# A change to a kernel

A Trainium2 kernel in raw Bass. Each change is traced through the code before it is run; then its result is given, and at the end why.

## The inputs

From the reference program:

~~~python
D_MODEL = 1024
BATCH = 1
SEQ = 256
DEPTH = 1
M_HEADS = 4
M_HEAD_DIM = 128
M_WIDTH = M_HEADS * M_HEAD_DIM
M_CONV = 4
M_CHUNK = 64
A_HEADS = 8
A_HEAD_DIM = 64
A_WIDTH = A_HEADS * A_HEAD_DIM
MOBA_BLOCK = 256
MOBA_TOPK = 3
Q_BLOCK = 64
ROPE_THETA = 10000.0
D_FF = ((8 * D_MODEL + 3 * 256 - 1) // (3 * 256)) * 256
N_MOD = 6
IN_SPLITS = (M_WIDTH, M_WIDTH, M_WIDTH, M_WIDTH, M_HEADS, M_HEADS, A_WIDTH, A_WIDTH, A_WIDTH, D_MODEL, D_MODEL)
D_IN = 4 * M_WIDTH + 2 * M_HEADS + 3 * A_WIDTH + 2 * D_MODEL
F_GATE_OFFSET = 4 * M_WIDTH + M_HEADS
RMS_EPS = 1e-6
DEPTH_2 = 2
N_MEM = 256
EPS = 1e-6
A_WIDTH_2 = 512
CONV_WIDTH = 3
POOL_WINDOWS = (2, 4, 8, 16)
POOL_GROUP = 128
B_WIDTH = 512
C_HEADS = 8
C_LATENT = 128
C_HEAD_DIM = 64
IDX_HEADS = 8
IDX_DIM = 64
DSA_TOPK_MAX = 256
Q_BLOCK_2 = 128
REL_BUCKETS = 32
REL_MAX_DIST = 128
D_HEADS = 4
D_KEY = 128
D_VAL = 128
CHUNK = 64
X_HEADS = 4
X_HEAD_DIM = 256
N_KEYS = 128
N_EXPERTS = 16384
PEER_HEADS = 8
PEER_TOPK = 16
def setup_inputs(seed=0):
    out = dict(first_inputs(seed))
    for name, value in second_inputs(seed + 1).items():
        if name != "x":
            out[name + "_2"] = value
    return out
def setup_inputs(seed=0):
    import zlib
    import numpy as np
    out = dict(_drawn_inputs(seed))
    spreads = {}
    factors = {'norm1_g': 7.333,
     'norm2_g': 4.44,
     'conv_b': 8.0,
     'm_norm_g': 7.896,
     'even_pool_scale_2': 3.864,
     'odd_kv_norm_2': 8.0,
     'odd_hg_norm_2': 8.0,
     'mem_norm_2': 8.0,
     'xattn_norm_2': 8.0,
     'peer_norm_2': 5.382,
     'final_norm_2': 2.826}
    for name, (base, spread) in spreads.items():
        noise = np.random.default_rng([zlib.crc32(name.encode()), seed]).standard_normal(out[name].shape)
        drawn = base * np.exp(spread * noise) if base else spread * noise
        out[name] = jnp.asarray(drawn.astype(out[name].dtype))
    for name, factor in factors.items():
        out[name] = (out[name] * factor).astype(out[name].dtype)
    return out
~~~

## The kernel

This version passes the check below. Parts that the changes do not touch are left out, as marked.

~~~python
from contextlib import ExitStack
import numpy as np
import concourse.bass as bass
from concourse import mybir
ALU = mybir.AluOpType
ACT = mybir.ActivationFunctionType
AXX = mybir.AxisListType.X
F32 = mybir.dt.float32
U32 = mybir.dt.uint32
I32 = mybir.dt.int32
F32R = mybir.dt.float32r
P = 128
S = 256
NT = S // P
D = 1024
KD = D // P
BLK = 512
EPS = 1e-6
NEG = -1e30
REMOVED = -3e38
MH, MDH, MW = 4, 128, 512
AH, ADH, AW = 8, 64, 512
DFF = 2816
NF = DFF // P
CH, CR, CDH = 8, 128, 64
IH, IDH = 8, 64
TOPK = 64
# ... lines 28 to 30 left out
PH, NK, PK = 8, 128, 16
# ... lines 32 to 34 left out
PARTS = 4
PW = 4096 // PARTS
RAW_RING, SPLIT_RING = 6, 3
# ... lines 38 to 47 left out
CONST = {}
# ... lines 49 to 61 left out
class Plan:
    def __init__(self):
        self.first, self.fills = {}, []
        self.marks, self.taken = 0, {"vector": 0, "scalar": 0}
    def add(self, stage, n=1, taker="vector", marks=None):
        self.first[stage] = len(self.fills), self.marks
# ... lines 68 to 71 left out
    def mark(self, stage, i=0):
        return self.fills[self.first[stage][0] + i][0]
    def bank(self, stage, i=0):
        return (self.first[stage][0] + i) % 8
    def before(self, stage, i=0):
        n = self.first[stage][0] + i - 8
        return self.fills[n][1:] if n >= 0 else None
    def took(self, stage, i=0):
# ... lines 80 to 85 left out
def units_of(plan, name, n, between={}):
# ... lines 87 to 96 left out
def make_plan():
# ... lines 98 to 129 left out
    for l in range(2):
# ... lines 131 to 163 left out
        for n in range(PH // 2):
            p.add(f"p_q{l}{n}", 2, taker="scalar")
            p.add(f"p_s{l}{n}")
            p.add(f"p_r{l}{n}", taker="scalar")
        if l == 0:
            p.add("x_k1", 4)
            p.add("x_v1", 4)
# ... lines 171 to 173 left out
def tiles_in_order():
    t = [("ada", i) for i in range(4)]
    t += [("z_qk", 1), ("z_qk", 3)] + [("z_n", 2 * i + 1) for i in range(5)]
    t += [(f"ada{i}", 0) for i in range(4, 12)]
    for c in range(2):
        t += [("merge", 8 * c + 1), ("merge", 8 * c + 3), ("merge", 8 * c + 7)]
    t += [("w_out", 1), ("w_out", 3)] + [(f"ff_u{i}", 0) for i in range(NF // 2)]
    t += [("down", i) for i in range(6)] + [("x_k0", 1), ("x_k0", 3), ("x_v0", 1), ("x_v0", 3)]
    t += [("e_z", 2 * i + 1) for i in range(4)] + [("e_out", 1), ("e_out", 3)]
    for l in range(2):
        if l:
            t += [("o_ik", 0), ("o_hf", 1), ("o_hi", 1), ("o_hg", 1), ("o_hq", 1), ("o_iq", 1), ("o_ql", 1), ("o_ql", 3)]
            t += [("o_out", 1), ("o_out", 3)]
        t += [(f"x_q{l}", 1), (f"x_q{l}", 3)]
        t += [(f"x_o{l}", 1), (f"x_o{l}", 3)]
        t += [(f"p_q{l}{n}", 1) for n in range(PH // 2)]
        if l == 0:
# ... lines 191 to 197 stand in the diff
    tile_no = {}
    for n, (stage, _) in enumerate(tiles):
        tile_no.setdefault(stage, n)
    with ExitStack() as ctx:
        def sb(name, shape, dt=F32):
            return ctx.enter_context(nc.sbuf_tensor(name, shape, dt))
        def sem(name):
            return ctx.enter_context(nc.semaphore(name))
        X = sb("X", [P, NT, D])
        H = sb("H", [P, NT, D])
        HT_hi = sb("HT_hi", [P, KD, S], F32R)
        HT_lo = sb("HT_lo", [P, KD, S], F32R)
        W = sb("W", [P, RAW_RING, PW])
        W_hi = sb("W_hi", [P, SPLIT_RING, PW], F32R)
        W_lo = sb("W_lo", [P, SPLIT_RING, PW], F32R)
# ... lines 213 to 220 left out
        banks = ctx.enter_context(nc.psum_tensor("banks", [P, 8, 512], F32))
        bias_scratch = nc.dram_tensor("bias_scratch", [8, 2 * S], F32).ap()
        def area(at, *shape):
            n = int(np.prod(shape))
            v = arena[:, at:at + n]
            if len(shape) == 1:
                return v
            names = "abc"[:len(shape)]
            return v.rearrange(f"p ({' '.join(names)}) -> p {' '.join(names)}", **dict(zip(names[1:], shape[1:])))
        def stat(at, *shape):
            n = int(np.prod(shape))
            v = st[:, at:at + n]
            if len(shape) == 1:
                return v
            names = "abc"[:len(shape)]
            return v.rearrange(f"p ({' '.join(names)}) -> p {' '.join(names)}", **dict(zip(names[1:], shape[1:])))
# ... lines 237 to 241 left out
        causal = named_cols(const, CONST, "causal").rearrange("p (t s) -> p t s", t=NT)
# ... lines 243 to 261 left out
        fT = area(8712, NF, S)
        silu_g = area(14344, 2, 512)
        memT = area(0, KD, S)
        e_z = area(2048, 16, S)
# ... lines 266 to 270 left out
        e_yT = area(10856, 8, S)
# ... lines 272 to 320 left out
        o_mask = area(19216, NT, S)
        o_score = area(19728, NT, S)
        o_work = area(20240, NT, S)
# ... lines 324 to 331 left out
        pe_filled = sem("pe_filled")
# ... lines 333 to 338 left out
        def S_(name):
            if name not in named:
                named[name] = sem(name)
            return named[name]
        class Steps:
# ... lines 344 to 350 left out
            def overlap(self, ins):
                n = self.count[id(self.own)] = self.count.get(id(self.own), 0) + 1
                ins.then_inc(self.own, 1)
                if n > 1:
                    self.eng.wait_ge(self.own, n - 1)
            def all(self):
                self.eng.wait_ge(self.own, self.count[id(self.own)])
# ... lines 358 to 363 left out
        def filled(eng, stage, i=0):
            eng.wait_ge(pe_filled, plan.mark(stage, i))
            return banks[:, plan.bank(stage, i), :]
        def after(eng, stage, i=0):
            who, n = plan.took(stage, i)
            eng.wait_ge(took[who], n)
        used, n_signals = [], 0
        for n, (stage, i) in enumerate(tiles):
            if stage == "ada":
                used.append([("ada_summed", PARTS * n + part + 1) for part in range(PARTS)])
                continue
            last = plan.first["down"][1] + i + 1 if stage == "down" else plan.mark(stage, i)
            if stage == "merge" and i % 8 == 7:
                used.append([(None, last - 1)] * 2 + [(None, last)] * 2)
                continue
            with_signal = 1 if (stage, i) == ("down", 5) else PARTS - 1
            used.append([("part_used", n_signals + part + 1) if part < with_signal else (None, last) for part in range(PARTS)])
            n_signals += with_signal
        split = [n for n, (stage, i) in enumerate(tiles) if is_split(stage, i)]
        def wait_used(eng, n, part):
            name, count = used[n][part]
            eng.wait_ge(S_(name) if name else pe_filled, count)
        def wait_landed(eng, n, part):
            slot, turn = (PARTS * n + part) % RAW_RING, (PARTS * n + part) // RAW_RING
            eng.wait_ge(part_landed[slot], 16 * (turn + 1))
            return W[:, slot, :]
        def parts_before(n):
            return PARTS * split.index(n)
        def used_before(layer, phase):
            v_phases, u_phases = 2 * layer + phase // 2, 2 * layer + (phase + 1) // 2
# ... lines 394 to 396 left out
        def _(sp):
            sp.dma_start(X[:], io["x"].rearrange("b (t p) d -> p (b t) d", p=P)).then_inc(S_("x_in"), 16)
            sp.dma_start(const[:], io["const"]).then_inc(S_("const_in"), 16)
            for m in range(PARTS * len(tiles)):
                if m >= RAW_RING:
                    n, part = divmod(m - RAW_RING, PARTS)
                    if n in split:
# ... lines 404 to 411 stand in the diff
            sp.wait_ge(S_("final_ready"), NT)
            sp.dma_start(io["out"].rearrange("b (t p) d -> p (b t) d", p=P), H[:]).then_inc(S_("out_written"), 16)
            sp.wait_ge(S_("out_written"), 16)
        @block.gpsimd
        def _(po):
            def row(dst, name, at=0, n=None):
# ... lines 418 to 423 left out
            po.wait_ge(S_("ada_summed"), 3 * PARTS)
            po.dma_start(small[:], io["small"]).then_inc(S_("small_in"), 16)
            row(b_rows, "gate_b", 0, 8 + 5 * BLK).then_inc(S_("b_rows_in"), 16)
# ... lines 427 to 432 left out
            def low(stage, i=None):
                first = tile_no[stage]
                count = sum(st == stage for st, _ in tiles) if i is None else 1
                for n in range(first + (i or 0), first + (i or 0) + count):
                    assert parts_before(n) == lows[0]
                    for part in range(PARTS):
                        slot = lows[0] % SPLIT_RING
                        lows[0] += 1
                        po.wait_ge(S_("hi_made"), lows[0])
                        po.tensor_tensor(W_lo[:, slot, :], W[:, (PARTS * n + part) % RAW_RING, :],
                                         W_hi[:, slot, :].bitcast(F32), ALU.subtract).then_inc(S_("lo_made"), 1)
            low("z_qk")
            low("z_n")
            po.wait_ge(S_("m_row_free"), 1)
            row(m_row, "m_norm").then_inc(S_("m_row_in"), 16)
            def load_gain(n):
                po.wait_ge(S_("h_ready"), NT * (n - 1))
                row(gain[:, n % 2, :], "norm", n * D, D).then_inc(S_(f"gain_in{n % 2}"), 16)
            po.wait_ge(pe_filled, plan.mark("ada11"))
            load_gain(2)
            for i in (0, 1, 3, 4):
                low("merge", i)
            low("w_out", 0)
            po.wait_ge(pe_filled, plan.mark("merge", 15))
            po.dma_start(mem_in, io["mem"].rearrange("b (t p) d -> p (b t) d", p=P)).then_inc(S_("mem_in"), 16)
            low("w_out", 1)
            low("ff_u0")
            load_gain(3)
            for i in range(1, NF // 2):
# ... lines 462 to 472 stand in the diff
            def gathers(layer):
                for phase in range(2 * NT):
                    table = io[("u", "v")[phase % 2] + str(layer)]
                    t = phase // 2
                    by_v, by_pe = used_before(layer, phase)
                    n = (layer * 2 * NT + phase) * STEPS
                    pairs = (NT * layer + t) * (PH // 2)
                    if phase % 2 == 0:
                        po.wait_ge(S_("eid_ready"), pairs + 1)
                    def half_step(i, half, first):
# ... lines 483 to 485 left out
                        if not first:
# ... lines 487 to 498 left out
                    if phase % 2 == 0:
                        po.wait_ge(S_("eid_ready"), pairs + PH // 2)
# ... lines 501 to 503 left out
                                po.wait_ge(rows_used["tensor"], i * PE_ROWS + (by_pe - PE_ROWS + PE_ROWS // 2 * (half + 1)))
                                po.wait_ge(rows_used["vector"], i * 2 + (by_v - 2 + half + 1))
                            else:
                                po.wait_ge(rows_used["vector"], i * RING + (by_v - RING + HALF * (half + 1)))
                            half_step(i, half, False)
            def low_cross(layer):
# ... lines 510 to 521 stand in the diff
            row(h_row, "hg_norm").then_inc(S_("odd_in"), 16)
            row(kv_row, "kv_norm").then_inc(S_("odd_in"), 16)
            po.dma_start(h_mask.rearrange("p a b -> p (a b)"), io["masks"]).then_inc(S_("odd_in"), 16)
            for name in ("hf", "hi", "hg", "hq", "iq", "ql"):
                low(f"o_{name}")
            po.wait_ge(S_("hgrn_done"), 1)
            po.wait_ge(S_("scratch_written"), 16)
            for t in range(NT):
                src = bass.AP(tensor=bias_scratch.tensor, offset=P * (1 - t), ap=[[1, P], [2 * S, 8], [1, S]])
                po.dma_start(hankel[:, t, :].rearrange("p (h s) -> p h s", h=8), src).then_inc(S_("hankel_in"), 16)
            load_gain(9)
# ... lines 533 to 539 stand in the diff
                b = plan.before(stage, i)
                if b:
                    pe.wait_ge(took[b[0]], b[1])
                return banks[:, plan.bank(stage, i), :]
            def raw(n, part):
                return wait_landed(pe, n, part).rearrange("p (k n) -> p k n", k=2)
            def product(n, fills, act):
                banks_ = [claim(stage, i) for stage, i, _ in fills]
                for part in range(PARTS):
                    if act is None:
                        q = parts_before(n) + part
                        pe.wait_ge(S_("lo_made"), q + 1)
                        hi, lo = (w[:, q % SPLIT_RING, :].rearrange("p (k n) -> p k n", k=2) for w in (W_hi, W_lo))
                        pairs = [(hi, HT_hi), (lo, HT_hi), (hi, HT_lo)]
                    else:
                        pairs = [(raw(n, part), act)]
                    for (stage, i, blocks), bank in zip(fills, banks_):
                        start = part == 0
                        for out, columns, tokens, stationary in blocks:
                            for j in range(2):
                                for m, (w, a) in enumerate(pairs):
                                    x, y = w[:, j, columns], a[:, 2 * part + j, tokens]
                                    last = part == PARTS - 1 and (out, j, m) == (blocks[-1][0], 1, len(pairs) - 1)
# ... lines 563 to 565 left out
                        if part == PARTS - 1:
                            mm.then_inc(pe_filled, 1)
                    if part < PARTS - 1:
                        mm.then_inc(S_("part_used"), 1)
            def cols_at(c, n):
                return slice(c, c + n)
            def transposes(stage, blocks, wait):
                i = 0
                for t in range(NT):
                    for g in range(len(blocks) // 4):
# ... lines 576 to 579 left out
                        mm.then_inc(pe_filled, 1)
# ... lines 581 to 586 left out
            def transposed(stage, n_tiles, act=None):
                for n in range(n_tiles):
                    product(tile_no[stage] + n, [two_blocks(stage, 2 * n + j, 2 * P * j) for j in range(2)], act)
            def natural(stage, n_tiles, act=None, first=None, at=0):
                first = tile_no[stage] if first is None else first
                for n in range(n_tiles):
                    product(first + n, [(stage, at + 2 * n + t, [(slice(0, BLK), slice(0, BLK), cols_at(t * P, P), False)])
                                        for t in range(NT)], act)
            def attend(name, units, scores, n_keys, base, between={}):
                def score(u):
                    mm = scores(u, claim(f"{name}_s{u}"))
                    mm.then_inc(pe_filled, 1)
                score(0)
                score(1)
                for u, (p, t) in enumerate(units):
# ... lines 602 to 616 left out
                    mm.then_inc(pe_filled, 1)
            def weighted(stage, i, t, heads, PT, values, width, n_keys, last, slot=lambda h: h):
# ... lines 619 to 625 left out
                mm.then_inc(pe_filled, 1)
# ... lines 627 to 631 left out
                def step(i, start=False, stop=False):
                    for j, r in enumerate(PE_SLOTS):
                        pe.wait_ge(S_("diag_ready"), i * PE_ROWS + (before + j + 1))
                        pe.wait_ge(row_landed[r], i * 16 + 16 * (n + 1))
                        for c in range(2):
                            mm = pe.matmul(sums[c], diag[:, j, :], rows_u[:, r, c * BLK:(c + 1) * BLK],
                                           start=start and j == 0, stop=stop and j == PE_ROWS - 1)
                        mm.then_inc(rows_used["tensor"], 1)
# ... lines 640 to 645 left out
            def ada(i):
                bank = claim(f"ada{i}")
                for part in range(PARTS):
# ... lines 649 to 652 left out
                    mm.then_inc(pe_filled if part == PARTS - 1 else S_("part_used"), 1)
            pe.wait_ge(S_("rel_in"), 16)
            pe.wait_ge(S_("onehot_in"), 16)
            pe.matmul(claim("bias_rows")[0:8, :], rel_sb[:], onehot, start=True, stop=True).then_inc(pe_filled, 1)
# ... lines 657 to 659 left out
            for i in range(4):
                pe.wait_ge(S_("ada_summed"), PARTS * (i + 1))
# ... lines 662 to 664 left out
            mm.then_inc(pe_filled, 1)
# ... lines 666 to 674 left out
            mm.then_inc(pe_filled, 1)
# ... lines 676 to 683 left out
            pe.matmul(bank[:, 4:8], ones, lf[:, 0, :], start=False, stop=True).then_inc(pe_filled, 1)
            pe.wait_ge(S_("g_ready"), 1)
            for p in range(2):
# ... lines 687 to 691 left out
                mm.then_inc(pe_filled, 1)
# ... lines 693 to 720 left out
            for c in range(2):
                n = tile_no["merge"] + 3 * c
                natural("merge", 2, first=n, at=8 * c)
                for j in range(4):
                    t, m = j // 2, j % 2
                    bank = claim("merge", 8 * c + 4 + j)
# ... lines 727 to 729 left out
                    mm.then_inc(pe_filled, 1)
# ... lines 731 to 733 left out
            natural("w_out", 2)
            norm_T(1)
            after(pe, "T1", 3)
            for i in range(NF // 2):
                product(tile_no[f"ff_u{i}"], [two_blocks(f"ff_g{i}", 0, 0), two_blocks(f"ff_u{i}", 0, 2 * P)], None)
                if i == 4:
# ... lines 740 to 758 stand in the diff
            pe.wait_ge(S_("pooled_ready"), 1)
            pw = named_cols(small, SMALL, "pool_w").rearrange("p (g n) -> p g n", g=4)
            for i in range(2):
                bank = claim("e_pool", i)
                for b in range(2):
                    mm = pe.matmul(bank[:, b * S:(b + 1) * S], pw[:, 2 * i + b, :], e_pool[:, 2 * i + b, :],
# ... lines 765 to 771 stand in the diff
                product(tile_no["o_ik"], [
                    ("o_ckv", 0, [(cols_at(t * (P + 8), P + 8), slice(0, P + 8), cols_at(t * P, P), False) for t in range(NT)]),
                    ("o_ik", 0, [(slice(0, S), cols_at(P + 8, P), slice(0, S), True)])], None)
                natural("o_hf", 1)
                natural("o_hi", 1)
                natural("o_hg", 1)
# ... lines 778 to 784 left out
                mm.then_inc(pe_filled, 1)
# ... lines 786 to 790 left out
                def decays(n):
                    for i in range(2):
# ... lines 793 to 799 left out
                        mm.then_inc(pe_filled, 1)
                decays(0)
                for n, h in enumerate(LEVELS):
# ... lines 803 to 805 left out
                    for i in range(1 if h == P else NT):
                        bank = claim(f"h_s{n}", i)
                        for hd in range(HH):
                            s = slice(i * P, (i + 1) * P)
                            q = slice(P, 2 * P) if h == P else s
                            mm = pe.matmul(bank[:, hd * P:(hd + 1) * P], h_KE[n % 2][:, hd, s], h_QE[n % 2][:, hd, q],
                                           start=True, stop=True)
                        mm.then_inc(pe_filled, 1)
                for t in range(NT):
# ... lines 815 to 818 left out
                    mm.then_inc(pe_filled, 1)
                pe.wait_ge(S_("hscores_ready"), NT)
                for t in range(NT):
# ... lines 822 to 827 left out
                    mm.then_inc(pe_filled, 1)
                for u in range(8):
# ... lines 830 to 835 left out
                    mm.then_inc(pe_filled, 1)
# ... lines 837 to 856 left out
                for t in range(NT):
# ... lines 858 to 861 left out
                    mm.then_inc(pe_filled, 1)
# ... lines 863 to 867 left out
            for l in range(2):
# ... lines 869 to 891 left out
                natural(f"x_o{l}", 2)
                norm_T(6 + 3 * l)
                after(pe, f"T{6 + 3 * l}", 3)
                for n in range(PH // 2):
                    transposed(f"p_q{l}{n}", 1)
                    if n == 0:
                        pe.wait_ge(S_("keys_in"), 16 * (l + 1))
                    after(pe, f"p_q{l}{n}", 1)
                    for t in range(NT):
# ... lines 901 to 904 left out
                        mm.then_inc(pe_filled, 1)
                if l == 0:
                    transposed("x_k1", 2, memT)
                    natural("x_v1", 2, memT)
# ... lines 909 to 911 left out
        def _(act):
            step = Steps(act, "scalar_step", "scalar")
            def rstd(n_heads, sums, out, width, signal=None):
                step(act.activation(out, sums, ACT.Ln, scale=1.0 / width, bias=eps_col))
                step(act.activation(out, out, ACT.Exp, scale=-0.5), signal)
            eps_col = stat(600, 1)
            highs = [0]
            def high(stage, first=0, end=PARTS, i=0):
                n = tile_no[stage] + i
                for part in range(first, end):
                    q = highs[0]
# ... lines 923 to 935 stand in the diff
                    at = n % 2 * NT + t
                    step(act.activation(H[:, t, :], src[:, t, :], ACT.Square, accum_out=stat(604 + at, 1)))
                    rstd(1, stat(604 + at, 1), stat(608 + at, 1), D, "rstd_ready")
            def attend(name, units, scale, PT, n_keys, base, sums):
                def probabilities(u):
# ... lines 941 to 948 left out
                for u, (p, t) in enumerate(units):
# ... lines 950 to 952 left out
            def leave(name, u, p, t, PT, n_keys):
                bank = filled(act, f"{name}_t{u}")
                kt = n_keys(t)
                src = bank.rearrange("p (h s t) -> p h s t", h=2, s=NT)[:, :, 0:kt, :]
                step.free(act.activation(PT[:, 2 * p:2 * p + 2, 0:kt, t * P:(t + 1) * P], src, ACT.Copy),
# ... lines 958 to 964 left out
            step.free(act.activation(stat(448, 2 * KD), filled(act, "ada")[:, 0:2 * KD], ACT.Copy), "ada")
            for i in range(4):
                after(act, "T0", i)
                t, g = i // 2, i % 2
                p = (slice(None), slice(4 * g, 4 * g + 4), slice(t * P, (t + 1) * P))
                act.activation(HT_hi[p], h0T[p], ACT.Copy).then_inc(S_("hT_hi"), 1)
# ... lines 971 to 990 left out
            for u, (p, t) in enumerate(m_units):
# ... lines 992 to 1004 left out
            high("merge")
            high("merge", i=1)
            for c in range(2):
                after(act, "merge", 8 * c + 3)
                step(act.activation(sg, sg, ACT.Sigmoid), "gate_ready")
                if c == 0:
                    high("merge", i=3)
                    high("merge", i=4)
# ... lines 1013 to 1021 left out
            for i in range(NF // 2):
                if i + 1 < NF // 2:
                    high(f"ff_u{i + 1}", 0, 3)
                bank = filled(act, f"ff_g{i}")
                if i >= 2:
                    after(act, f"ff_u{i - 2}")
                step.free(act.activation(silu_g[:, i % 2, :], bank, ACT.Silu), f"ff_g{i}")
                if i + 1 < NF // 2:
                    high(f"ff_u{i + 1}", 3)
# ... lines 1031 to 1043 stand in the diff
                    norm(7, X, lambda t: after(act, f"p_v0{t}", 1))
                    high_T("T7")
                    high("o_ik", 3)
                    high("o_hf")
                    high("o_hi")
                    for t in range(NT):
# ... lines 1050 to 1120 left out
                for t in range(NT):
# ... lines 1122 to 1125 left out
                    def diagonals(i, first):
                        for j, r in enumerate(PE_SLOTS):
                            if not first:
                                act.wait_ge(rows_used["tensor"], i * PE_ROWS + (before - PE_ROWS + j + 1))
                            act.activation(diag[:, j, :], ident, ACT.Copy, scale=p_w[:, t, bass.ds(i * RING + r, 1)])\
# ... lines 1131 to 1139 left out
        def _(v):
            step = Steps(v, "vector_step", "vector")
            def tt(out, a, b, op, signal=None):
                step(v.tensor_tensor(out, a, b, op), signal)
            def ts(out, a, s1, op0, s2=None, op1=None, signal=None):
                step(v.tensor_scalar(out, a, s1, s2, op0, op1) if op1 else v.tensor_scalar(out, a, s1, None, op0), signal)
            def stt(out, a, s, b, op0, op1, signal=None, accum=None):
                step(v.scalar_tensor_tensor(out=out, in0=a, scalar=s, in1=b, op0=op0, op1=op1, accum_out=accum), signal)
            def norm(n, src, g, shift=None, signal="h_ready", dst=H):
                for t in range(NT):
                    v.wait_ge(S_("rstd_ready"), NT * n + t + 1)
                    stt(dst[:, t, :], src[:, t, :], stat(608 + n % 2 * NT + t, 1), g, ALU.mult, ALU.mult,
                        signal if shift is None else None)
                    if shift is not None:
                        tt(H[:, t, :], H[:, t, :], shift, ALU.add, signal)
# ... lines 1155 to 1166 left out
            splits = [0]
            def split_T(stage):
                for i in range(4):
                    t, g = i // 2, i % 2
                    p = (slice(None), slice(4 * g, 4 * g + 4), slice(t * P, (t + 1) * P))
                    bank = filled(v, stage, i).rearrange("p (b t) -> p b t", b=4)
# ... lines 1173 to 1178 stand in the diff
                    out = dst[:, 2 * i:2 * i + 2, :]
                    ins = v.tensor_copy(out, bank) if scale is None else v.tensor_scalar(out, bank, scale, None, ALU.mult)
                    step.free(ins, stage, i, wait=(i == first + n - 1))
            def softmax_max(name, units, mask, scale, between={}):
                for u, (p, t) in enumerate(units):
                    bank = filled(v, f"{name}_s{u}").rearrange("p (h s) -> p h s", h=2)
# ... lines 1185 to 1189 left out
                    else:
                        ins = v.tensor_tensor(out, bank, mask(t).unsqueeze(1).to_broadcast([P, 2, S]), ALU.add)
                    step.free(ins, f"{name}_s{u}")
                    step(v.tensor_reduce(stat(616, 2), out, AXX, ALU.max))
                    ts(stat(612 + 2 * (u % 2), 2), stat(616, 2), -scale, ALU.mult, signal="smax_ready")
                    for i in between.get(u - 2, ()):
                        take_ada(f"ada{i}", 0, i)
                for u in (len(units) - 2, len(units) - 1):
                    for i in between.get(u, ()):
                        take_ada(f"ada{i}", 0, i)
                self_base[0] += len(units)
            self_base = [0]
            def take_weighted(stage, i, out, sums, width, ready=None):
                n = out.shape[-1] // width
                bank = filled(v, stage, i)
                r = stat(640 - 8, n)
                if len(sums.shape) == 4:
# ... lines 1207 to 1210 left out
            def head_norm(x, heads, squares, tmp, t):
                tt(tmp, x, x, ALU.mult)
                step(v.tensor_reduce(squares[:, t, :], tmp.rearrange("p (h d) -> p h d", h=heads), AXX, ALU.add))
            def add_to_x(stage, scale=None):
                for i in range(4):
                    c, t = i // 2, i % 2
                    xs = X[:, t, c * BLK:(c + 1) * BLK]
# ... lines 1218 to 1220 left out
                    else:
                        step(v.tensor_tensor(junk_v, bank, scale[:, c * BLK:(c + 1) * BLK], ALU.mult))
# ... lines 1223 to 1259 left out
            for i in range(4):
# ... lines 1261 to 1263 left out
                v.wait_ge(S_("hT_hi"), splits[0])
# ... lines 1265 to 1353 left out
            for u, (p, t) in enumerate(m_units):
# ... lines 1355 to 1358 left out
                if u >= 2:
                    v.wait_ge(pe_filled, plan.mark(f"m_t{u - 2}"))
                for h in range(2):
                    c = slice(h * S, (h + 1) * S)
                    ins = v.scalar_tensor_tensor(out=probs[:, u % 2, c], in0=bank[:, c], scalar=MDH ** -0.5,
# ... lines 1364 to 1395 left out
            for t in range(NT):
                x = hm[:, t, :]
                tt(x.rearrange("p (h d) -> p h d", h=MH), x.rearrange("p (h d) -> p h d", h=MH),
                   stat(104, NT, 4)[:, t, :].unsqueeze(2).to_broadcast([P, MH, MDH]), ALU.mult)
                tt(x, x, m_row, ALU.mult)
                tt(Z[:, t, MO:MO + MW], x, Z[:, t, MO:MO + MW], ALU.mult)
            a_units = [(p, t) for p in range(4) for t in range(NT)]
            softmax_max("a", a_units, lambda t: causal[:, t, :], ADH ** -0.5, ADA_IN_A)
# ... lines 1404 to 1411 left out
            for c in range(2):
                for j in range(4):
                    bank = filled(v, "merge", 8 * c + j)
                    step.free(v.tensor_tensor(sg[:, j, :], bank, b_g[:, j // 2, c * BLK:(c + 1) * BLK], ALU.add),
                              "merge", 8 * c + j)
                v.wait_ge(S_("gate_ready"), c + 1)
                for t in range(NT):
                    h = H[:, t, c * BLK:(c + 1) * BLK]
                    for m in range(2):
                        i = 8 * c + 4 + 2 * t + m
                        bank = filled(v, "merge", i)
                        step.free(v.tensor_tensor(sg[:, 2 * m + t, :], bank, sg[:, 2 * m + t, :], ALU.mult), "merge", i)
                    tt(h, sg[:, t, :], sg[:, 2 + t, :], ALU.add, "merged_ready")
# ... lines 1425 to 1428 left out
            for i in range(NF // 2):
                after(v, f"ff_g{i}")
                bank = filled(v, f"ff_u{i}")
                f = fT[:, 2 * i:2 * i + 2, :].rearrange("p a b -> p (a b)")
                step.free(v.tensor_tensor(f, bank, silu_g[:, i % 2, :], ALU.mult), f"ff_u{i}")
                if i == 3:
# ... lines 1435 to 1440 stand in the diff
            def take_mem_keys(l):
                take_blocks(f"x_k{l}", 4, x_kTs[l])
            def take_mem_values(l):
                if l:
                    v.wait_ge(pe_filled, plan.mark(f"x_v{l}", 3))
                for i in range(4):
                    c, t = i // 2, i % 2
                    bank = filled(v, f"x_v{l}", i)
                    step.free(v.tensor_copy(x_vs[l][:, t, c * BLK:(c + 1) * BLK], bank), f"x_v{l}", i)
# ... lines 1450 to 1454 left out
            take_blocks("e_z", 2, e_z)
            step(v.tensor_copy(e_pv[:, :, 16:], e_z[:, 0:4, :]))
            v.wait_ge(S_("inv_in"), 16)
            for g in range(4):
                src = e_pv[:, g, :]
                for j in range(g + 1):
                    dst = e_t[:, j % 2, :]
                    w = 1 << j
                    tt(dst[:, w:], src[:, w:], src[:, 0:S + 16 - w], ALU.add)
                    step(v.tensor_copy(dst[:, 0:w], src[:, 0:w]))
                    src = dst
                tt(e_pool[:, g, :], src[:, 16:], e_inv[:, g, :], ALU.mult)
                tt(e_pool[:, g, :], e_pool[:, g, :], e_pv[:, g, 16:], ALU.subtract, "pooled_ready" if g == 3 else None)
            take_blocks("e_z", 4, e_z, first=2)
            ec = named_cols(cols, COLS, "even_conv")
            tt(e_cu[:, :, 2:], e_z[:, 8:12, :], e_z[:, 4:8, :], ALU.mult)
            for b in range(4):
                y = e_yT[:, b, :]
                ts(y, e_cu[:, b, 0:S], ec[:, b:b + 1], ALU.mult)
# ... lines 1474 to 1480 stand in the diff
                for b in range(2):
                    g = 2 * i + b
                    ins = v.tensor_scalar(e_yT[:, 4 + g, :], bank[:, b * S:(b + 1) * S], ps[:, g:g + 1], None, ALU.mult)
                    if b:
# ... lines 1485 to 1490 stand in the diff
                split_T("T7")
                bank = filled(v, "o_ckv")
                step.free(v.tensor_copy(o_c, bank[:, 0:NT * (P + 8)].rearrange("p (t n) -> p t n", t=NT)), "o_ckv")
                bank = filled(v, "o_ik")
                step.free(v.tensor_copy(o_ikT, bank[:, 0:S]), "o_ik")
                v.wait_ge(S_("odd_in"), 64)
                tmp = h_KE[0][:, 0:2, :].rearrange("p a b -> p (a b)")
                tt(tmp, lb_row[:, 0, :], lb_row[:, 1, :], ALU.max)
                tt(lb_row[:, 0, :], lb_row[:, 0, :], tmp, ALU.subtract)
                tt(lb_row[:, 1, :], lb_row[:, 1, :], tmp, ALU.subtract, "lb_diff")
# ... lines 1501 to 1511 left out
                tt(tmp, lb_row[:, 0, :], lb_row[:, 1, :], ALU.add)
                step(v.reciprocal(tmp, tmp))
                tt(lb_row[:, 0, :], lb_row[:, 0, :], tmp, ALU.mult)
                ts(lb_row[:, 1, :], lb_row[:, 0, :], -1.0, ALU.mult, 1.0, ALU.add)
# ... lines 1516 to 1519 left out
                for t in range(NT):
                    after(v, "o_hf", t)
                    tt(h_f[:, t, :], h_f[:, t, :], lb_row[:, 1, :], ALU.mult)
                    tt(h_f[:, t, :], h_f[:, t, :], lb_row[:, 0, :], ALU.add)
                    ts(h_kn[:, t, :], h_f[:, t, :], -1.0, ALU.mult, 1.0, ALU.add, signal="forget_ready")
# ... lines 1525 to 1530 left out
                def decay(n):
                    after(v, f"h_d{n}", 1)
                    step.overlap(v.tensor_tensor(h_KE[n % 2], h_kT, h_E[n % 2], ALU.mult))
                    tt(h_QE[n % 2], h_qT, h_E[n % 2], ALU.mult, "level_ready")
                decay(0)
                for n, h in enumerate(LEVELS):
# ... lines 1537 to 1547 left out
                    if n > 1:
                        tt(h_sc, h_sc, h_tmp, ALU.add)
                for t in range(NT):
# ... lines 1551 to 1553 left out
                    tt(h_sc[:, t, :, :], h_sc[:, t, :, :], h_tmp[:, t, :, :], ALU.add, "hscores_ready")
# ... lines 1555 to 1562 left out
                for t in range(NT):
                    x = h_o[:, t, :]
                    tt(x.rearrange("p (h d) -> p h d", h=HH), x.rearrange("p (h d) -> p h d", h=HH),
                       stat(304, NT, 4)[:, t, :].unsqueeze(2).to_broadcast([P, HH, P]), ALU.mult)
                    tt(x, x, h_row, ALU.mult)
                    tt(yd[:, t, :], x, h_g[:, t, :], ALU.mult, "hgrn_done" if t else None)
                for u in range(8):
                    t, p = u // 4, u % 4
                    after(v, "idx", u)
                    for h in range(2):
                        if h == 0 and p == 0:
                            ts(o_iw, o_c[:, t, P:P + 8], IH ** -0.5, ALU.mult)
                        hd = head_of(2 * p + h)
                        if hd == 0:
                            ts(o_score[:, t, :], o_rel[:, u % 2, 0:S], o_iw[:, 0:1], ALU.mult)
# ... lines 1578 to 1590 stand in the diff
                    take_weighted("o_pv", i, H[:, t, g * BLK:(g + 1) * BLK], sums[:, t, 4 * g:4 * g + 4], P)
                take_T("lat_T", latT)
                for t in range(NT):
                    bank = filled(v, "o_yc", t)
                    step.free(v.tensor_copy(H[:, t, 0:BLK], bank), "o_yc", t)
                split_T("o_yT")
                add_to_x("o_out")
            o_iw = stat(312, 8)
            def top16(jobs):
                for values, index, src, work in jobs:
                    step.overlap(v.max(values[:, 0:8], src))
                for values, index, src, work in jobs:
                    step.overlap(v.max_index(index[:, 0:8], values[:, 0:8], src))
                for values, index, src, work in jobs:
                    step.overlap(v.match_replace(work, values[:, 0:8], src, REMOVED))
                for values, index, src, work in jobs:
                    step.overlap(v.max(values[:, 8:16], work))
                for values, index, src, work in jobs:
                    step.overlap(v.max_index(index[:, 8:16], values[:, 8:16], work))
                step.all()
# ... lines 1611 to 1613 left out
            def candidates(h0, h1):
# ... lines 1615 to 1617 left out
                shape = [P, h1 - h0, PK, PK]
                tt(cand, v16[:, :, 0, :].unsqueeze(3).to_broadcast(shape),
                   v16[:, :, 1, :].unsqueeze(2).to_broadcast(shape), ALU.add)
            def top_heads(h0, h1):
                cut = [slice((h - h0) * S, (h - h0 + 1) * S) for h in range(h0, h1)]
                top16([(p_top[:, h, :], p_pos[:, h, :], p_cand[:, c], p_work[:, c]) for h, c in zip(range(h0, h1), cut)])
            def keys_of(t, h0, h1):
                e = slice(h0 * PK, h1 * PK)
                pos = p_pos[:].rearrange("p h k -> p (h k)")[:, e]
                step.overlap(v.tensor_scalar(p_bits[:, 0, e], pos, 4, None, ALU.logical_shift_right))
# ... lines 1628 to 1632 left out
                for a in range(2):
                    step.overlap(v.tensor_tensor(eq[a].rearrange("p (n m) -> p n m", m=PK),
# ... lines 1635 to 1766 left out
def lay_out(a):
# ... lines 1768 to 1774 left out
    ada = cut(a["ada_w"][0])
# ... lines 1776 to 1787 left out
    down = np.concatenate([a["w_down"][0], np.zeros((2 * P, D), np.float32)], 0)
# ... lines 1789 to 1792 left out
    for l in range(2):
        if l:
# ... lines 1795 to 1799 left out
            hq, hf, hi, hg = cut(wi[:, h0:h0 + 2048])
# ... lines 1801 to 1833 left out
~~~

## The check

Each version is built for the chip and then run in the instruction-level simulator with its race detector on. The run must end, and the outputs must be finite and agree with the reference within bounds. A version can fail by a data race, a semaphore race, a deadlock, NaN or inf, wrong values, a read of memory that it has not written, or a refusal by the build. The simulator fills memory that was never written with NaN and refuses most reads of bytes that still belong to an earlier tile.

## Change 1, to the kernel above

~~~diff
--- before.py
+++ after.py
@@ -191,7 +191,7 @@
             t += [("x_k1", 1), ("x_k1", 3), ("x_v1", 1), ("x_v1", 3)]
     return t
 def is_split(stage, i):
-    return not (stage.startswith(("ada", "down", "x_k", "x_v", "e_out")) or stage == "merge" and i % 8 == 7)
+    return not (stage.startswith("ada") or stage in ("x_k1", "x_v1") or stage == "merge" and i % 8 == 7)
 def build(nc, io):
     plan = make_plan()
     tiles = tiles_in_order()
@@ -404,8 +404,6 @@
                         sp.wait_ge(S_("lo_made"), parts_before(n) + part + 1)
                     else:
                         wait_used(sp, n, part)
-                    if tiles[n] == ("down", 5):
-                        wait_landed(sp, n, part)
                 n, part = divmod(m, PARTS)
                 sp.dma_start(W[:, m % RAW_RING, :], io["weights"][n][:, part * PW:(part + 1) * PW])\
                     .then_inc(part_landed[m % RAW_RING], 16)
@@ -462,11 +460,15 @@
                 low(f"ff_u{i}")
                 if i == 5:
                     load_gain(4)
+            low("down")
             po.wait_ge(pe_filled, plan.mark("down", 3))
             po.dma_start(e_inv.rearrange("p a b -> p (a b)"), io["pool_inv"]).then_inc(S_("inv_in"), 16)
+            low("x_k0")
             load_gain(5)
+            low("x_v0")
             load_gain(6)
             low("e_z")
+            low("e_out")
             def load_keys(layer):
                 po.wait_ge(pe_filled, plan.mark(f"x{layer}_s3"))
                 po.dma_start(p_keys.rearrange("p a b -> p (a b)"), io["keys"][layer]).then_inc(S_("keys_in"), 16)
@@ -510,12 +512,14 @@
                 low(f"x_q{layer}")
                 load_keys(layer)
                 low(f"x_o{layer}")
-                for n in range(PH // 2):
+                low(f"p_q{layer}0")
+                if layer == 0:
+                    load_gain(7)
+                load_gain(8 + 2 * layer)
+                for n in range(1, PH // 2):
                     low(f"p_q{layer}{n}")
             low_cross(0)
             gathers(0)
-            load_gain(7)
-            load_gain(8)
             low("o_ik")
             after(po, "p_v01", 1)
             row(lb_row.rearrange("p a b -> p (a b)"), "gamma").then_inc(S_("odd_in"), 16)
@@ -533,7 +537,6 @@
             low("o_out")
             low_cross(1)
             gathers(1)
-            load_gain(10)
         @block.tensor
         def _(pe):
             def claim(stage, i=0):
@@ -740,19 +743,24 @@
                     norm_T(2)
             for i in range(4):
                 claim("down", i)
-            after(pe, f"ff_u{NF // 2 - 1}")
             for i in range(6):
+                pe.wait_ge(S_("f_split"), i + 1)
                 n_parts = min(PARTS, NF - PARTS * i)
                 for part in range(n_parts):
-                    k = PARTS * i + part
-                    w = wait_landed(pe, tile_no["down"] + i, part)
+                    q = parts_before(tile_no["down"] + i) + part
+                    pe.wait_ge(S_("lo_made"), q + 1)
+                    hi, lo = W_hi[:, q % SPLIT_RING, :], W_lo[:, q % SPLIT_RING, :]
+                    k = PARTS * (i % 2) + part
                     for t in range(NT):
                         for c in range(2):
-                            mm = pe.matmul(banks[:, plan.bank("down", 2 * c + t), :], fT[:, k, t * P:(t + 1) * P],
-                                           w[:, c * BLK:(c + 1) * BLK], start=(k == 0), stop=(k == NF - 1))
+                            for m, (x, w) in enumerate(((HT_hi, hi), (HT_lo, hi), (HT_hi, lo))):
+                                mm = pe.matmul(banks[:, plan.bank("down", 2 * c + t), :], x[:, k, t * P:(t + 1) * P],
+                                               w[:, c * BLK:(c + 1) * BLK], start=(i + part + m == 0),
+                                               stop=(PARTS * i + part == NF - 1 and m == 2))
                     mm.then_inc(pe_filled if part == n_parts - 1 else S_("part_used"), 1)
-            transposed("x_k0", 2, memT)
-            natural("x_v0", 2, memT)
+            pe.wait_ge(S_("mem_split"), 2)
+            transposed("x_k0", 2)
+            natural("x_v0", 2)
             norm_T(4)
             after(pe, "T4", 3)
             transposed("e_z", 4)
@@ -765,7 +773,8 @@
                                    start=True, stop=True)
                 mm.then_inc(pe_filled, 1)
             after(pe, "e_pool", 1)
-            natural("e_out", 2, e_yT)
+            pe.wait_ge(S_("e_split"), 2)
+            natural("e_out", 2)
             def odd():
                 norm_T(7)
                 after(pe, "T7", 3)
@@ -923,13 +932,18 @@
                     assert q == parts_before(n) + part, (stage, i, part)
                     highs[0] += 1
                     if q >= SPLIT_RING:
-                        wait_used(act, split[(q - SPLIT_RING) // PARTS], (q - SPLIT_RING) % PARTS)
+                        former = split[(q - SPLIT_RING) // PARTS]
+                        wait_used(act, former, (q - SPLIT_RING) % PARTS)
+                        if tiles[former] == ("down", 5):
+                            act.wait_ge(S_("lo_made"), q - SPLIT_RING + 1)
                     act.activation(W_hi[:, q % SPLIT_RING, :], wait_landed(act, n, part), ACT.Copy).then_inc(S_("hi_made"), 1)
             def high_T(stage):
                 for i in range(4):
                     t, g = i // 2, i % 2
                     bank = filled(act, stage, i).rearrange("p (b t) -> p b t", b=4)
                     act.activation(HT_hi[:, 4 * g:4 * g + 4, t * P:(t + 1) * P], bank, ACT.Copy).then_inc(S_("hT_hi"), 1)
+            def high_S(src, b):
+                act.activation(HT_hi[:, b:b + src.shape[1], :], src, ACT.Copy).then_inc(S_("hT_hi"), 1)
             def norm(n, src, ready):
                 for t in range(NT):
                     ready(t)
@@ -1031,13 +1045,40 @@
                 if i == 2:
                     act.wait_ge(S_("mem_in"), 16)
                     norm(2, mem_in, lambda t: None)
+            high("down", 0, 3)
+            for i in range(6):
+                if i < 2:
+                    after(act, f"ff_u{min(2 * i + 1, NF // 2 - 1)}")
+                    act.wait_ge(pe_filled, plan.mark(f"ff_u{NF // 2 - 1}"))
+                else:
+                    act.wait_ge(pe_filled, plan.first["down"][1] + i - 1)
+                after(act, f"ff_u{min(2 * i + 1, NF // 2 - 1)}")
+                high_S(fT[:, 4 * i:4 * i + 4, :] if i < 5 else fT[:, 4 * i:4 * i + 2, :], PARTS * (i % 2))
+                if i == 1:
+                    high("down", 3)
+                if i:
+                    high("down", i=i)
+            for b in range(2):
+                act.wait_ge(pe_filled, plan.first["down"][1] + 5 + b)
+                high_S(memT[:, 4 * b:4 * b + 4, :], 4 * b)
+            high("x_k0", 0, 3)
             norm(3, X, lambda t: after(act, "down", 2 + t))
+            high("x_k0", 3)
+            high("x_k0", i=1)
             norm(4, X, lambda t: act.wait_ge(S_("h_ready"), 3 * NT + t + 1))
+            high("x_v0")
+            high("x_v0", i=1)
             high("e_z", 0, 3)
             high_T("T4")
             high("e_z", 3)
             for i in range(1, 4):
                 high("e_z", i=i)
+            act.wait_ge(pe_filled, plan.mark("e_z", 7))
+            for b in range(2):
+                act.wait_ge(S_("e_yT_ready"), b + 1)
+                high_S(e_yT[:, 4 * b:4 * b + 4, :], 4 * b)
+            high("e_out")
+            high("e_out", i=1)
             for l in range(2):
                 if l:
                     high("o_ik", 0, 3)
@@ -1173,6 +1214,11 @@
                     splits[0] += 1
                     v.wait_ge(S_("hT_hi"), splits[0])
                     step.free(v.tensor_tensor(HT_lo[p], bank, HT_hi[p].bitcast(F32), ALU.subtract), stage, i, wait=(i == 3))
+            def split_S(src, b, signal):
+                p = (slice(None), slice(b, b + src.shape[1]))
+                splits[0] += 1
+                v.wait_ge(S_("hT_hi"), splits[0])
+                step(v.tensor_tensor(HT_lo[p], src, HT_hi[p].bitcast(F32), ALU.subtract), signal)
             def take_blocks(stage, n, dst, scale=None, first=0):
                 for i in range(first, first + n):
                     bank = filled(v, stage, i).rearrange("p (b t) -> p b t", b=2)
@@ -1435,6 +1481,10 @@
                     norm(2, mem_in, gain_of(2))
                 if i == 4:
                     take_T("T2", memT)
+            for i in range(6):
+                split_S(fT[:, 4 * i:4 * i + 4, :] if i < 5 else fT[:, 4 * i:4 * i + 2, :], PARTS * (i % 2), "f_split")
+            for b in range(2):
+                split_S(memT[:, 4 * b:4 * b + 4, :], 4 * b, "mem_split")
             add_to_x("down", mod[:, 5, :])
             norm(3, X, gain_of(3), dst=X)
             norm(4, X, gain_of(4))
@@ -1474,7 +1524,7 @@
                 for j in (1, 2):
                     stt(y, e_cu[:, b, j:j + S], ec[:, 4 * j + b:4 * j + b + 1], y, ALU.mult, ALU.add)
             take_blocks("e_z", 2, e_z, first=6)
-            tt(e_yT[:, 0:4, :], e_yT[:, 0:4, :], e_z[:, 12:16, :], ALU.mult)
+            tt(e_yT[:, 0:4, :], e_yT[:, 0:4, :], e_z[:, 12:16, :], ALU.mult, "e_yT_ready")
             ps = named_cols(cols, COLS, "pool_scale")
             for i in range(2):
                 bank = filled(v, "e_pool", i)
@@ -1485,6 +1535,9 @@
                         step.free(ins, "e_pool", i)
                     else:
                         step(ins)
+            step(v.tensor_copy(e_yT[:, 7, 0:1], e_yT[:, 7, 0:1]), "e_yT_ready")
+            for b in range(2):
+                split_S(e_yT[:, 4 * b:4 * b + 4, :], 4 * b, "e_split")
             add_to_x("e_out")
             def odd():
                 norm(7, X, gain_of(7))
@@ -1578,13 +1631,15 @@
                         else:
                             stt(o_score[:, t, :], o_rel[:, u % 2, h * S:(h + 1) * S], o_iw[:, hd:hd + 1],
                                 o_score[:, t, :], ALU.mult, ALU.add, "rel_used" if h else None)
-                for t in range(NT):
-                    tt(o_work[:, t, :], o_score[:, t, :], causal[:, t, :], ALU.add)
-                    for r in range(TOPK // 8):
-                        step(v.max(stat(616, 8), o_work[:, t, :]))
-                        step(v.match_replace(o_work[:, t, :], stat(616, 8), o_work[:, t, :], REMOVED))
-                    ts(o_work[:, t, :], o_work[:, t, :], REMOVED / 2, ALU.is_gt, NEG, ALU.mult)
-                    tt(o_mask[:, t, :], o_work[:, t, :], causal[:, t, :], ALU.add)
+                tt(o_work, o_score, causal, ALU.add)
+                for r in range(TOPK // 8):
+                    for t in range(NT):
+                        step.overlap(v.max(stat(464 + 8 * t, 8), o_work[:, t, :]))
+                    for t in range(NT):
+                        step.overlap(v.match_replace(o_work[:, t, :], stat(464 + 8 * t, 8), o_work[:, t, :], REMOVED))
+                step.all()
+                ts(o_work, o_work, REMOVED / 2, ALU.is_gt, NEG, ALU.mult)
+                tt(o_mask, o_work, causal, ALU.add)
                 softmax_max("o", [(p, t) for t in range(NT) for p in range(4)], lambda t: o_mask[:, t, :], 1.0)
                 for i in range(4):
                     t, g = i // 2, i % 2
~~~

### Trace

1. Hunks in diff order:
- `is_split`: `down`, `x_k0`, `x_v0` and `e_out` join the split tiles. This touches W_hi, W_lo, `hi_made` and `lo_made`.
- SP: the `("down", 5)` `wait_landed` is removed.
- Pool: `low` calls are added; gains 7, 8 and 10 load earlier.
- PE: `down` reads HT_hi/HT_lo halves and waits `f_split`; x_k0, x_v0 and e_out use HT; `mem_split` and `e_split` are new.
- ACT: `high_S`, the ring wait for down 5, and the new order of `high`.
- Vector: `split_S`, `f_split`, `mem_split`, `e_yT_ready`, `e_split`, and a one-element copy.
- Vector: top-k over both t with `step.overlap` and `stat(464 + 8*t, 8)`.

2. Tile order. `tiles_in_order` gives ff_u0..10, down 0..5, x_k0 twice, x_v0 twice, e_z four times, e_out twice. ACT issues `high("down", 0, 3)`, then down part 3, down 1..5, x_k0, x_v0, e_z, e_out. Pool issues `low` in the same order. The assert `q == parts_before(n) + part` therefore holds in these printed calls, and `("e_out", i=1)` is the second tile. `startswith("ada")` still covers `ada` and `ada4`..`ada11`.

3. Does down 5 break a count? It has `n_parts = 22 - 20 = 2`. PE increments `part_used` once and `pe_filled` once; `used` has `with_signal = 1` and gives parts 1, 2 and 3 `(None, last)`. These agree. ACT and Pool both process four parts, the last two padded by `np.zeros((2 * P, D))`. SP refills a raw slot after `wait_ge(S_("lo_made"), parts_before(n) + part + 1)`. That also means ACT's copy finished, since Pool waited `hi_made`. The removed `wait_landed` covered parts nobody read; now ACT's `wait_landed` reads each.

4. W_hi for x_k0 parts 0, 1, 2 replaces down 5 parts 1, 2, 3. PE never reads parts 2 and 3, so `pe_filled` alone would not order Pool's read of W_hi there. The added `act.wait_ge(S_("lo_made"), q - SPLIT_RING + 1)` closes that. Pool's next W_lo write waits for the new `hi_made`, so it follows the earlier W_lo write as well. For other tiles PE itself waited `lo_made`, so `part_used` covers Pool.

5. HT slots during down. i=0: ACT waits `pe_filled` for ff_u10, the last reader of the old HT, and writes blocks 0..3. i=1 writes 4..7. i=2 waits `first + 1`, down 0 done, and rewrites 0..3. i=3 waits `first + 2`. i=5 waits `first + 4`, down 3 done, and writes 4..5 from fT[20:22]. PE reads `k = PARTS * (i % 2) + part`, which is 4 and 5 for i=5. Vector's HT_lo write waits `hT_hi`, itself behind that PE wait. PE waits `f_split` i+1. fT blocks 4i..4i+3 come from ff_u(2i) and ff_u(2i+1), and ACT waits `after` on min(2i+1, 10).

6. Could ACT and PE lock? At i=1 ACT has made both first halves, then `high("down", 3)` waits for down 0 part 0, which needs only `f_split` 1. `high("down", i=1)` part 3 waits for down 1 part 0, needing `f_split` 2, available. At i=2 the wait for down 0 needs weights already issued. At i=5 the wait for down 3 needs down 3's weights, issued on trip 3. Part 3 of down 5 waits only for its part 0. No cycle.

7. Accumulation: `start=(i + part + m == 0)` occurs once for each of the four banks `2*c + t`; `stop` at i=5, part=1, m=2. Each group has a whole bank, so the zero-region clearing the Trainium skill describes for PSUM hits no other open group. Operands are both F32R and 512 columns fit a bank. `claim` covers the former owners, so the dropped `after(pe, ff_u10)` leaves no bank unguarded; fT is no longer read by PE, and `f_split` orders HT.

8. mem. Block group 0 waits `first + 5` (down 4 done, last user of 0..3); group 1 waits `first + 6` (down 5). memT was taken at Vector's i=4 trip, ahead of the ff_u10 `took` that ACT waited for. PE waits `mem_split` 2. Vector then does `add_to_x` and norms 3 and 4. ACT runs `high("x_k0", 0, 3)`, norm 3, the rest of x_k0, norm 4, then x_v0. Norm 3 needs nothing from x_k0, and x_k0 needs only `mem_split` and Pool's `low`.

9. Does Pool stall that chain? `low("down")` precedes the wait for down; good. `load_gain(5)` waits `h_ready` 8, norm 3, after `low("x_k0")`. ACT reaches norm 3 without Pool's x_k0 work. `load_gain(6)` waits 10, norm 4, which Vector reaches from ACT's norm 4, placed before `high("x_v0")`. High parts of e_z wait for x_v0, whose lows are issued before `load_gain(6)`. ACT rewrites HT_hi for T4 after `filled` T4, which follows the x_v0 matmuls; the Trainium skill states that MATMULs complete in program order.

10. `hT_hi` count against `splits`: after T1 both sides run 6 for f, 2 for mem, 4 for T4, 2 for e_yT. Vector's T4 call is in left-out lines; the printed ACT order fits it. No mismatch appears.

11. e_out. ACT waits `mark("e_z", 7)`, so HT is free of e_z. `e_yT_ready` 1 follows the write of blocks 0..3. Blocks 4..7 are written, then the copy of `e_yT[:, 7, 0:1]` onto itself signals 2. Is the last pool write finished? `step.free(ins, "e_pool", i)` uses the default, and `softmax_max` reads `out` straight after such a `free`, so the default evidently waits; the body is left out. ACT reads only after 2. PE waits `e_split` 2. `high("e_out")` part 3 needs PE part 0, which needs only Vector's splits and lows. Pool's `low("e_out")` has no wait in between.

12. Gains. Gain 7 (slot 1) waits 12: norms 0..5 done, slot 1's last reader being norm 5. Gain 8 (slot 0) waits 14, norm 6. Gain 10 waits 18, norms to 8. Gain 9 keeps its place between. Each of these norms completes before the product of p_q{l}0, for T6 and T9 precede it, so Pool blocks on nothing that needs the later lows. Each `gain_in` semaphore has one load in flight, since the previous was consumed by the awaited norm.

13. Top-k. `overlap` increments and waits n-1. Numbers: max t0 = n, max t1 = n+1 (wait n), replace t0 = n+2 reads stat 464, whose op n is done; wait n+1. Replace t1 = n+3 reads stat 472, op n+1 done; wait n+2. Next round's max t0 reads o_work 0 after n+2 and overwrites stat 464, whose reader n+2 is done. Max t1 follows a wait for n+3. The final round is closed by `step.all()`. The combined `tt` shapes are [P, 2, 256] for o_work, o_score, causal and o_mask; the areas 19216, 19728 and 20240 abut at 512 words.

14. Is stat 464..479 free? `stat(448, 2 * KD)` ends at 463, and 600 upward is separate. Other users in left-out lines cannot be seen; no printed one overlaps.

15. Precision: three F32R products replace one fp32 product, as already used for the other products feeding the same checks. The dropped lo·lo term is small; a flipped top-k selection is only a residual risk.

16. Weighing: no fault is established. The riskiest new access is ACT overwriting W_hi of down 5 parts 2 and 3 while Pool may still read it, closed by the added `lo_made` wait. Next is the HT_hi half reuse, closed by `plan.first["down"][1] + i - 1`. The remaining doubts are the unseen users of stat 464 and rounding. The forecast is a pass.

Verdict before the run: it passes the check (chance of passing: 87 in 100).

### Result

The version passed the check.

## Why change 1 passed

A near version failed with a data race:

~~~text
RaceCondition: Single-core race (core 0)
WRITE(W_hi) without proper synchronization with prior op READ(W_hi) which is Pool instruction #138, but this WRITE is only synchronized with Pool instructions through #137.
Prior Instruction I-984 :  PL TensorTensor wait:S[hi_made]>=119 out=[dt.float32r@W_lo_set+1024:[[3072, 128], [1, 1024]]] in=[dt.float32@W_set:[[6144, 128], [1, 1024]], dt.float32@W_hi_set+1024:[[3072, 128], [1, 1024]]] op=AluOpType.subtract  update:S[lo_made]++1
[cut]
~~~

From that version to this one:

~~~diff
--- before.py
+++ after.py
@@ -933,5 +933,8 @@
                     highs[0] += 1
                     if q >= SPLIT_RING:
-                        wait_used(act, split[(q - SPLIT_RING) // PARTS], (q - SPLIT_RING) % PARTS)
+                        former = split[(q - SPLIT_RING) // PARTS]
+                        wait_used(act, former, (q - SPLIT_RING) % PARTS)
+                        if tiles[former] == ("down", 5):
+                            act.wait_ge(S_("lo_made"), q - SPLIT_RING + 1)
                     act.activation(W_hi[:, q % SPLIT_RING, :], wait_landed(act, n, part), ACT.Copy).then_inc(S_("hi_made"), 1)
             def high_T(stage):
~~~

The change could most easily break at the reuse of `W_hi` after `("down", 5)`. `n_parts = min(PARTS, NF - PARTS * i)` is 2 there, so PE reads parts 0 and 1 and never waits `lo_made` for parts 2 and 3. ACT and Pool still split all four parts. `used` gives parts 1 to 3 the wait `(None, last)`, a PE count that does not cover Pool's reads of parts 2 and 3.

Recounted, 24 split tiles precede `down` (2 + 5 + 4 + 2 + 11). `("down", 5)` is therefore split tile 29, with q = 116 to 119. The near version's message names a Pool subtract waiting `S[hi_made]>=119`, so q = 118, part 2, slot 118 % 3 = 1. That matches `W_hi_set+1024`. The next write of the slot is q = 121, `x_k0` part 1. It was ordered only through Pool #137, while the read is #138.

The one differing line that orders them is `act.wait_ge(S_("lo_made"), q - SPLIT_RING + 1)`, a wait for 119 there. The deciding rule comes from the message: a write must be synchronised with the earlier read on another engine. Which wait covers which part comes from the code.

The trace in hindsight. The forecast was right. Step 4 decided it: it found that PE never reads parts 2 and 3, so `pe_filled` leaves Pool's read unordered, and named the added wait. The near run confirms this.

Step 6 has one false phrase, "Part 3 of down 5 waits only for its part 0". For q = 119 the former q is 116, also in `("down", 5)`, so ACT waits `lo_made` 117 too. PE had already waited for that value, so no cycle follows.

Step 11 inferred the default of `step.free`, step 10 the place of Vector's T4 call, and step 14 the other users of stat 464 to 479, all from left-out lines. The pass settles these doubts and the rounding doubt of step 15 for the simulator only. A chip run is not run.

To carry over. When tiles move onto a ring that one engine fills and two others read, check any tile whose last parts the final consumer skips: its completion count does not cover the intermediate reader unless the final consumer itself waited for that reader, so the refill needs a wait that does cover it, here that reader's own semaphore.
